# A change to a kernel

A Trainium2 kernel in raw Bass. Each change is traced through the code before it is run; then its result is given, and at the end why.

## The inputs

From the reference program:

~~~python
D_MODEL = 1024
BATCH = 1
SEQ = 512
DEPTH = 1
MEM_LEN = 256
FOX_HEADS = 8
FOX_HEAD_DIM = 64
DSA_HEADS = 8
DSA_HEAD_DIM = 64
IDX_HEADS = 8
IDX_DIM = 64
MEM_HEADS = 4
MEM_HEAD_DIM = 128
BRANCH_WIDTH = 512
N_BRANCHES = 3
D_FF = 2816
ROPE_THETA = 10000.0
Q_BLOCK = 128
TOPK_MAX = 256
EPS = 1e-6
SPLIT_SIZES = (
    BRANCH_WIDTH, BRANCH_WIDTH, BRANCH_WIDTH,
    FOX_HEADS,
    BRANCH_WIDTH, DSA_HEAD_DIM, DSA_HEAD_DIM,
    IDX_HEADS * IDX_DIM, IDX_DIM, IDX_HEADS,
    BRANCH_WIDTH,
    N_BRANCHES * D_MODEL,
)
SPLIT_POINTS = tuple(int(v) for v in np.cumsum(SPLIT_SIZES)[:-1])
D_IN = int(sum(SPLIT_SIZES))
D_MIX = D_MODEL
C_CONV = D_MIX // 2
C_POOL = D_MIX - C_CONV
CONV_HEADS = 8
CONV_WIDTH = 31
POOL_WINDOWS = (2, 4, 8, 16)
N_POOL_GROUPS = len(POOL_WINDOWS)
POOL_GROUP = C_POOL // N_POOL_GROUPS
D_IN_2 = 2 * C_CONV + C_POOL
D_FF_2 = ((8 * D_MODEL // 3 + 255) // 256) * 256
RMS_EPS = 1e-6
LN_EPS = 1e-5
_drawn_inputs = setup_inputs
def setup_inputs(seed=0):
    out = dict(first_inputs(seed))
    for name, value in second_inputs(seed + 1).items():
        if name != "x":
            out[name + "_2"] = value
    return out
def setup_inputs(seed=0):
    import zlib
    import numpy as np
    out = dict(_drawn_inputs(seed))
    spreads = {}
    factors = {'ffn1_norm': 4.72,
     'mix_norm': 4.511,
     'mem_norm': 8.0,
     'fox_q_norm': 8.0,
     'fox_k_norm': 8.0,
     'dsa_q_norm': 8.0,
     'dsa_k_norm': 8.0,
     'mem_q_norm': 8.0,
     'mem_k_norm': 8.0,
     'ffn2_norm': 6.614,
     'b_in_2': 38.186,
     'b_dw_2': 20.163,
     'ln_g_2': 84.683,
     'ln_b_2': 200.0,
     'g_mix_2': 8.0,
     's_pool_2': 8.0,
     'g_ffn_2': 8.0}
    for name, (base, spread) in spreads.items():
        noise = np.random.default_rng([zlib.crc32(name.encode()), seed]).standard_normal(out[name].shape)
        drawn = base * np.exp(spread * noise) if base else spread * noise
        out[name] = __import__('jax').numpy.asarray(drawn.astype(out[name].dtype))
    for name, factor in factors.items():
        out[name] = (out[name] * factor).astype(out[name].dtype)
    return out
~~~

## The kernel

This version passes the check below. Parts that the changes do not touch are left out, as marked.

~~~python
from contextlib import ExitStack
import numpy as np
import concourse.bass as bass
from concourse import mybir
ALU = mybir.AluOpType
ACT = mybir.ActivationFunctionType
F32 = mybir.dt.float32
F32R = mybir.dt.float32r
I32 = mybir.dt.int32
P = 128
D = 1024
S = 512
MEM = 256
DK = D // P
BW = 512
BK = BW // P
HEADS = 8
HD = 64
MHEADS = 4
FF = 2816
FC = FF // P
QB = S // P
TOPK = min(256, S // 4)
TAPS = 31
WINDOWS = (2, 4, 8, 16)
PADW = WINDOWS[-1]
EPS = 1e-6
LN_EPS = 1e-5
MASKED = -1.0e30
TAKEN = -3.0e38
TURN_RAD = float(2 * np.pi)
TURN_PARTS = (6.28125, 0.0019378662109375, -2.562999725341797e-06, 3.968374517882012e-09)
ROUNDER = 1.5 * 2.0 ** 23
PI_BELOW = 3.1415925
RING = 4
LEAD = 2
FIRST = ((0, slice(0, 2 * P)), (0, slice(2 * P, 4 * P)), (1, slice(0, 4 * P)), (0, slice(4 * P, 8 * P)),
         (1, slice(4 * P, 8 * P)))
FIRST_AT = (0, 2, 3, 4, 6)
DVE_LOWS = 4
WARM = 7
IN_STEPS = (["ik"] + ["fq"] * 4 + ["fk"] * 4 + ["iq", "mq", "iq", "dq"] + ["fv", "km", "vm", "dq"] * 3
            + ["fv", "km", "vm", "dk", "mq", "iq", "mq", "mq", "iq"])
GATES = 3 * DK
# ... lines 45 to 47 left out
U_IN = U_DN1 + N_DN
U_BR = U_IN + N_IN
U_WO = U_BR + N_BR
U_GU2 = U_WO + N_WO
# ... lines 52 to 56 left out
UNITS = U_DN3 + N_DN
STACK = 4
BLOCK = P // STACK
STACKED = (1, 2, 3)
CONV_BLOCKS = len(STACKED) * STACK
TAP_GROUPS = (TAPS + STACK) // STACK
VEC_COLS = {}
# ... lines 64 to 69 left out
NV = sum(n for _, n in VEC_COLS.values())
IN2_STEPS = ["a", "s"] * 4 + ["p"] * 4
WINDOW_OF = (3, 2, 1, 0)
CONV_AFTER = {6: 1, 8: 2, 9: 3}
FIRST_GROUP = {1: 2, 2: 0, 3: 0}
DVE_TAPS = {0: TAPS, 1: STACK * FIRST_GROUP[1] - 1}
STEP_TAPS = {"a": 5, "s": 5, "p": 0}
ITEMS = ([("idx", h, q, (q + 1) * P) for q in range(1, QB) for h in range(HEADS)]
# ... lines 78 to 80 left out
N_IDX = sum(it[0] == "idx" for it in ITEMS)
PAIRS, IDX_PAIRS = len(ITEMS) // 2, N_IDX // 2
TURN_LAG, WEIGH_LAG = 1, 2
ROUNDS = TOPK // 8
FLUSH = 3
FILLS = ([14, 14, 20] + [{"idx": 12, "fox": 10, "dsa": 10, "mem": 8}[ITEMS[2 * p][0]] for p in range(PAIRS)]
         + [0] * WEIGH_LAG)
GATE_MM = 3 * DK
POOL_HALF = [(k, m) for ks, ms in (((7, 6), (2, 3, 6, 7)), ((5, 4), (2, 3, 6, 7)), ((7, 6, 5, 4), (4, 5)),
                                   ((7, 6, 5, 4), (0, 1))) for k in ks for m in ms]
def gate_steps():
    done, out = 0, []
    for n, k in enumerate(FILLS):
        done += k
        while len(out) < GATES and done >= GATE_MM * (len(out) + 1):
            out.append(n - FLUSH)
    return out + [PAIRS + WEIGH_LAG - 1] * (GATES - len(out))
GATE_STEP = gate_steps()
LAST_READ = [next(n for n in range(len(FILLS)) if sum(FILLS[:n + 1]) >= GATE_MM * (GATES - 1) + 3 * k + 3) - FLUSH
             for k in range(DK)]
def build(nc, T):
    ctx = ExitStack()
    with ctx:
        base = [16512]
        def at(name, shape, dt, offset=None):
            size = int(np.prod(shape[1:])) * 4
            if offset is None:
                offset = base[0]
                base[0] += size + (-size) % 32
            return nc.alloc_sbuf_tensor_at(name, shape, dt, offset=offset)
# ... lines 111 to 155 left out
        ones = at("ones", [P, P], F32)
        bd = at("ones_by_head", [P, P], F32)
# ... lines 158 to 178 left out
        def v(name, c=0):
            o = VEC_COLS[name][0] + c
            return vec[:, o:o + 1]
        def gate_slot(g):
            if g < 15:
                return gates_own[:, g, :]
            if g < 19:
                return gates_late[:, g - 15, :]
            return gates_last[:, g - 19, :] if g < 23 else gates_end[:, 0, :]
# ... lines 188 to 193 left out
        bd_r = at("ones_by_head_rounded", [P, P], F32R, big + 27 * K2 + 1024)
        ones_r = at("ones_rounded", [P, P], F32R, big + 27 * K2 + 1536)
# ... lines 196 to 199 left out
        bank = [ctx.enter_context(nc.psum_tensor(f"bank{i}", [P, S], F32)) for i in range(8)]
        sems = {}
        def sem(name):
            if name not in sems:
                sems[name] = ctx.enter_context(nc.semaphore(name))
            return sems[name]
# ... lines 206 to 215 left out
        NORM = ("fq", "fk", "dk", "dq", "mq", "km")
        ROPE = ("iq", "ik", "dq", "dk")
        TURN = ("fv", "vm", "ik", "dk")
        INPUTS = ("ffn1", "mix", "ffn2", "mix2", "ffn3", "final")
        NORMS = ("ffn1", "mix", "mem", "ffn2", "mix2", "ln", "ffn3", "final")
        def fed(name, m):
            return INPUTS.index(name) * DK + m + 1
        def added(name, m):
            return fed(name, m) - DK
        def squares(name):
            return (DK - 1) + (POOL_SQUARES - 1) * (name == "final")
        def totalled(name):
            return (INPUTS.index(name) + 1) * (DK - 1) - (POOL_SQUARES - 1) * (name == "final")
        def nth(name):
            return NORMS.index(name) + 1
        def upto_step(steps, kinds, j):
            return sum(k in kinds for k in steps[:j + 1])
        def chunk_of(steps, j):
            return steps[:j].count(steps[j])
        def tokens(kind):
            return MEM if kind in ("km", "vm") else S
        def heads(kind):
            return 1 if kind in ("mq", "km") else 2
        def chunk_id(n):
            kind, hd = ITEMS[n][:2]
            return {"fox": hd // 2, "dsa": 4 + hd // 2, "mem": 8 + hd}[kind]
        heads_bank = bank[7]
        norm_banks = bank[2:4]
        def ends_chunk(p):
            return IDX_PAIRS <= p < PAIRS and (p == PAIRS - 1 or chunk_id(2 * p) != chunk_id(2 * p + 2))
        def chunk_home(c):
            return (fq, dq, mq)[c // 4][:, c % 4, :]
        def chunk_parts(c):
            return (och[:, c - 8, :], ocl[:, c - 8, :]) if c >= 8 else (xh[:, c, :], xl[:, c, :])
        SPLITS = {}
# ... lines 251 to 255 left out
        LAST = max(SPLITS) + 1
        POOL_SQUARES = 5
        MEM_STEP = 0
        SEARCH0 = HEADS // 2
        def gate_unit(g):
            return U_IN + len(IN_STEPS) + g
        def gates_at(n):
            return [g for g in range(GATES) if GATE_STEP[g] + 1 == n]
        def stacked_part(c, b, s):
            return stacked[s * BLOCK:(s + 1) * BLOCK, STACK * (c - 1) + b, TAPS - s:TAPS - s + S]
        def glu_part(c, b):
            return glu[b * BLOCK:(b + 1) * BLOCK, c, TAPS - 1:]
        block = ctx.enter_context(nc.Block())
        @block.sync
        def _(sp):
            def first_x(m):
                sp.dma_start(h[:, m, :], T["x_t"][:, m, :]).then_inc(sem(f"x_loaded{m}"), 16)
            def constant(dst, src):
                sp.dma_start(dst[:, :], T[src]).then_inc(sem("constants_loaded"), 16)
            def first_weights(part):
                u, cols = FIRST[part]
                sp.dma_start(raw[:, u, cols], T["weights"][u, :, cols]
                             ).then_inc(raw_loaded[u] if part >= 3 else sem(f"first_raw{part}"), 16)
# ... lines 279 to 290 left out
            constant(ident, "identity")
            constant(ones, "ones")
            sp.dma_start(raw[:, 3, :], T["weights"][3]).then_inc(raw_loaded[3], 16)
            constant(bd, "ones_by_head")
            constant(cmask, "causal_mask")
            sp.dma_start(pos[:, :], T["positions"]).then_inc(sem("positions_loaded"), 16)
            def weights(first, end):
                with sp.Fori(first, end) as i:
                    for s in range(RING):
                        sp.wait_ge(unit_done, i * RING + (s - RING + 1))
                        sp.dma_start(raw[:, s, :], T["weights"][bass.ds(i * RING + s, 1)].rearrange("a p n -> p (a n)")
                                     ).then_inc(raw_loaded[s], 16)
# ... lines 303 to 318 left out
        def _(pool):
            def low_part(u, i=None):
                pool.wait_ge(high_done, u + 1 if i is None else i * RING + (u + 1))
                pool.tensor_tensor(wl[:, u % RING, :], raw[:, u % RING, :], wh[:, u % RING, :].bitcast(F32),
                                   ALU.subtract).then_inc(low_done, 1)
            def low_parts(first, end):
                start, stop = -(-first // RING), end // RING
                for u in range(first, start * RING):
                    low_part(u)
                with pool.Fori(start, stop) as i:
                    for s in range(RING):
                        low_part(s, i)
                for u in range(stop * RING, end):
                    low_part(u)
            added_up = [0]
            def add_square(total, square):
                pool.tensor_tensor(total, total, square, ALU.add).then_inc(sem("squares_added"), 1)
                added_up[0] += 1
                pool.wait_ge(sem("squares_added"), added_up[0])
            def add_squares(name):
                for m in range(1, POOL_SQUARES):
                    pool.wait_ge(sem("input_square"), fed(name, m))
                    add_square(tiles[0][:, :], tiles[m][:, :])
            pool.wait_ge(sem("first_low"), len(FIRST) + DVE_LOWS - 2)
            pool.sem_inc(low_done, DVE_LOWS)
            pool.wait_ge(sem("squares_totalled"), DK - 1)
            low_parts(DVE_LOWS, U_IN + 2)
            for j in range(2, len(IN_STEPS) + 2):
                low_part(U_IN + j)
                m = j - MEM_STEP - 4
                if 1 <= m < DK:
                    pool.wait_ge(sem("mem_square"), m + 1)
                    add_square(mem_in[:, 0, :], mem_in[:, m, :])
                i = j - 2
                if IN_STEPS[i] in NORM:
                    k, n = upto_step(IN_STEPS, NORM, i), tokens(IN_STEPS[i])
                    pool.wait_ge(sem("in_square_high"), k)
                    pool.tensor_tensor(sq_low[k % 2][:, 0:n], sq_in[k % 2][:, 0:n], sq_high[k % 2][:, 0:n].bitcast(F32),
                                       ALU.subtract).then_inc(sem("in_square_low"), 1)
            for g in range(GATES):
                low_part(gate_unit(g) + 2)
                pool.wait_ge(sem("gates_out"), g + 1)
                pool.tensor_tensor(gate_slot(g), gate_slot(g), rstd[:, :], ALU.mult).then_inc(sem("gates_scaled"), 1)
            low_parts(U_BR + 2, U_GU2 + 2)
            low_parts(U_GU2 + 2, U_IN2 + 2)
            low_parts(U_IN2 + 2, U_GU3 + 2)
            low_parts(U_GU3 + 2, UNITS)
            add_squares("final")
        @block.tensor
        def _(pe):
            def products(out, u, k, rh, rl, start, stop):
                w = slice(k * P, (k + 1) * P)
                pe.matmul(out, wh[:, u % RING, w], rh, start=start, stop=False)
                pe.matmul(out, wl[:, u % RING, w], rh, start=False, stop=False)
                return pe.matmul(out, wh[:, u % RING, w], rl, start=False, stop=stop)
            def project(u, out, rh, rl, low_at, n=S, inside=None, behind=None, low=low_done, then=None):
                pe.wait_ge(low, low_at)
                for k in range(DK):
                    mm = products(out, u, k, rh[:, k, 0:n], rl[:, k, 0:n], k == 0, k == DK - 1)
                    if k == DK - 1:
                        mm.then_inc(unit_done, 1)
                    if k == behind:
                        inside()
                    if then and k == behind + 3:
                        then()
            def spread_unit(u, rh, rl, low_at, first=(), held=(None,)):
                pe.wait_ge(low_done, low_at)
                for m in first or range(DK):
                    if first and m == held[0]:
                        pe.wait_ge(sem(held[1]), held[2])
                    mm = products(bank[m][:, :], u, m, rh, rl, bool(first), False)
                mm.then_inc(unit_done, 1)
            def spread_last(name, u, first, second):
                pe.wait_ge(low_done, u + 2)
                for m in range(DK):
                    mm = products(bank[m][:, :], u, m, *first, False, False)
                    if m == DK - 1:
                        mm.then_inc(unit_done, 1)
                    mm = products(bank[m][:, :], u + 1, m, *second, False, True)
                    mm.then_inc(sem(f"{name}_gathered") if m < DK - 1 else unit_done, 1)
            def pair_start(name, u0, out0, out1):
                for k in range(DK + 3):
                    for unit, out, c in ((u0, out0, k), (u0 + 1, out1, k - 3)):
# ... lines 402 to 406 left out
                        else:
                            for part, (of, cols) in enumerate(FIRST):
                                if of == unit and cols.start == c * P:
                                    pe.wait_ge(sem("first_low"), part + 1)
                        if unit == u0:
                            pe.wait_ge(sem("input_low"), fed(name, c))
                            if c == 0 and name != "ffn1":
                                pe.wait_ge(sem("residual_added"), added(name, 1))
                        mm = products(out, unit, c, xh[:, c, :], xl[:, c, :], c == 0, c == DK - 1)
                        if c == DK - 1:
                            mm.then_inc(unit_done, 1)
            def sums(name):
                if name == "ffn1":
                    pe.wait_ge(sem("constants_loaded"), 16 * 4)
                pe.wait_ge(sem("squares_totalled"), totalled(name))
                for b in range(QB):
                    mm = pe.matmul(bank[4][:, b:b + 1], tiles[0][:, b * P:(b + 1) * P], ones[:, 0:1],
                                   start=True, stop=True)
                mm.then_inc(sem("norm_sum"), 1)
            def spread_factor(name):
                pe.wait_ge(sem("norm_inverse"), nth(name))
                for b in range(QB):
                    mm = pe.matmul(bank[5][:, b * P:(b + 1) * P], root[:, 1, b:b + 1].to_broadcast([P, P]),
                                   ident[:, :], start=True, stop=True)
                mm.then_inc(sem("norm_spread"), 1)
# ... lines 432 to 461 left out
            def stepped(fill):
                n_steps = len(IN_STEPS)
                for j in range(2, n_steps + FLUSH):
                    if j == 2:
                        pair_start("mix", U_IN, proj[0][:, :], proj[1][:, :])
                    if j < n_steps:
                        n = tokens(IN_STEPS[j])
                        if j >= 3:
                            pe.wait_ge(sem("in_taken"), j - 2)
                        if IN_STEPS[j] == "km" and chunk_of(IN_STEPS, j) == 0:
                            pe.wait_ge(sem("mem_low"), DK)
                        rh, rl = (mem_h, mem_l) if n == MEM else (xh, xl)
# ... lines 474 to 480 left out
                    for i in ((0, 1) if j == 2 else (j - 1,)):
# ... lines 482 to 484 left out
                        if kind in NORM:
                            k = upto_step(IN_STEPS, NORM, i)
                            if k == 1:
                                pe.wait_ge(sem("ones_rounded"), 2)
                            pe.wait_ge(sem("in_square_low"), k)
                            if k > 2:
                                pe.wait_ge(sem("in_normed"), k - 2)
                            group = (bd_r if heads(kind) == 2 else ones_r)[:, :]
                            pe.matmul(norm_banks[k % 2][:, 0:n], group, sq_high[k % 2][:, 0:n], start=True, stop=False)
                            pe.matmul(norm_banks[k % 2][:, 0:n], group, sq_low[k % 2][:, 0:n], start=False, stop=True
# ... lines 495 to 514 left out
                    if j == MEM_STEP + 11:
                        pe.wait_ge(sem("squares_added"), squares("mem"))
                        for b in range(MEM // P):
                            mm = pe.matmul(bank[6][:, b:b + 1], mem_in[:, 0, b * P:(b + 1) * P], ones[:, 0:1],
                                           start=True, stop=True)
                        mm.then_inc(sem("norm_sum"), 1)
# ... lines 521 to 531 left out
            def gate_products():
                for g in range(GATES):
                    u = gate_unit(g)
                    if g == 0:
                        pe.wait_ge(sem("in_taken"), len(IN_STEPS))
                    for k in range(DK):
                        for part in range(3):
                            if k == 0 and part == 0:
                                pe.wait_ge(low_done, u + 1)
                                if g >= 2:
                                    pe.wait_ge(sem("gates_out"), g - 1)
                            w = slice(k * P, (k + 1) * P)
                            mm = pe.matmul(bank[g % 2][:, :], (wl if part == 1 else wh)[:, u % RING, w],
                                           (xl if part == 2 else xh)[:, k, :],
                                           start=(k == 0 and part == 0), stop=(k == DK - 1 and part == 2))
                            if k == DK - 1 and part == 2:
                                mm.then_inc(unit_done, 1)
                            elif g == GATES - 1 and part == 2:
                                mm.then_inc(sem("input_read"), 1)
                            yield
            filler = gate_products()
            def fill(n):
                for _ in range(n):
                    next(filler, None)
            stepped(fill)
            def score_operands(n):
                kind, hd, q, ext = ITEMS[n]
                lo = HD * (hd % 2)
                if kind == "mem":
                    return mq[:, hd, q * P:(q + 1) * P], km[:, hd, 0:MEM]
                a = {"idx": iq, "fox": fq, "dsa": dq}[kind]
                left = a[lo:lo + HD, hd // 2, q * P:(q + 1) * P]
                right = (fk[lo:lo + HD, hd // 2, 0:ext] if kind == "fox"
                         else (ki if kind == "idx" else kd)[lo:lo + HD, 0:ext])
                return left, right
            def scores(p):
                kind, _, _, ext = ITEMS[2 * p]
                for n in (2 * p, 2 * p + 1):
                    if 3 <= n < N_IDX + 3:
                        pe.wait_ge(sem("relu_done"), n - 2)
                    elif n >= N_IDX + 3:
                        pe.wait_ge(sem("shifted"), n - 2 - N_IDX)
                parts = 1 if kind == "mem" or ext == P else 2
                size = ext // parts
                for part in range(parts):
                    for n in (2 * p, 2 * p + 1):
# ... lines 578 to 580 left out
                        mm = pe.matmul(score_banks[n % 3][:, cols], left, right[:, cols], start=True,
                                       stop=not (kind == "fox" and last))
                        if last and kind != "fox":
                            mm.then_inc(sem("scores"), 1)
                if kind == "fox":
# ... lines 586 to 588 left out
            def turn(p):
                for n in (2 * p, 2 * p + 1):
                    s = n - N_IDX
                    pe.wait_ge(sem("probs"), s + 1)
                    if s >= 2:
                        pe.wait_ge(sem("turned_out"), s - 1)
                    for b in range(ITEMS[n][3] // P):
                        mm = pe.transpose(bank[5 + s % 2][:, b * P:(b + 1) * P], soft[n % 4][:, b * P:(b + 1) * P],
                                          ident[:, :])
                    mm.then_inc(sem("turned"), 1)
            def weigh_block(n, b):
                kind, hd, q, ext = ITEMS[n]
                lo, hi = (0, P) if kind == "mem" else (HD * (hd % 2), HD * (hd % 2) + HD)
                val = {"fox": lambda: fv[:, b, hd * HD:(hd + 1) * HD], "dsa": lambda: dv[:, b, :],
                       "mem": lambda: vm[:, b, hd * P:(hd + 1) * P]}[kind]()
                mm = pe.matmul(heads_bank[lo:hi, q * P:(q + 1) * P], val, probs_t[n % 2][:, b * P:(b + 1) * P],
                               start=(b == 0), stop=(b == ext // P - 1))
                if b == ext // P - 1:
                    mm.then_inc(sem("weighed"), 1)
# ... lines 608 to 619 left out
                        weigh_block(n, b)
                        weigh_block(n + 1, b)
            pe.wait_ge(sem("in_taken"), len(IN_STEPS))
            pe.wait_ge(sem("in_normed"), upto_step(IN_STEPS, NORM, 99))
            pe.wait_ge(sem("in_roped"), upto_step(IN_STEPS, ROPE, 99))
            pe.wait_ge(sem("in_turned_out"), upto_step(IN_STEPS, TURN, 99))
            pe.wait_ge(sem("shared_keys"), 32)
            pe.wait_ge(sem("mask_rounded"), 1)
            def branch(m, n):
                if n == 0 and m >= 2:
                    pe.wait_ge(sem("branches_read"), m - 1)
                if n == 2 and m == 0:
                    pe.wait_ge(sem("heads_out"), 11)
                for k in range(BK):
                    b = (m * 3 + n) * BK + k
                    if b % DK == 0:
                        pe.wait_ge(low_done, U_BR + b // DK + 1)
                    if m == 0:
                        pe.wait_ge(sem("out_split"), n * BK + k + 1)
                    rh, rl, o = ((xh, xl, 0), (xh, xl, 4), (och, ocl, 0))[n]
                    mm = products(bank[3 * (m % 2) + n][:, :], U_BR + b // DK, b % DK,
                                  rh[:, o + k, :], rl[:, o + k, :], k == 0, k == BK - 1)
                    if b % DK == DK - 1:
                        mm.then_inc(unit_done, 1)
                    elif n == 2 and k == BK - 1:
                        mm.then_inc(sem("branches_even"), 1)
            for p in range(PAIRS + WEIGH_LAG):
                if p < PAIRS:
                    scores(p)
                if p == PAIRS + WEIGH_LAG - 1:
                    for _ in filler:
                        pass
                    pe.wait_ge(sem("gates_out"), GATES - 1)
                    branch(0, 0)
                if p - WEIGH_LAG >= IDX_PAIRS:
                    weigh(p - WEIGH_LAG)
                fill(FILLS[FLUSH + p])
                if IDX_PAIRS <= p - TURN_LAG < PAIRS:
                    turn(p - TURN_LAG)
            pe.wait_ge(sem("shifted"), len(ITEMS) - N_IDX)
            pe.wait_ge(sem("turned_out"), len(ITEMS) - N_IDX)
            pe.wait_ge(sem("gates_out"), GATES)
            for m in range(DK):
                for n in range(3):
                    if m or n:
                        branch(m, n)
            pe.wait_ge(sem("branches_read"), DK - 1)
            for f in range(N_WO - 2):
                pe.wait_ge(sem("merged_low"), f + 1)
                spread_unit(U_WO + f, mgh[:, f, :], mgl[:, f, :], U_WO + f + 1,
                            first=(6, 7, 0, 1, 2, 3, 4, 5) if f == 0 else (), held=(3, "branches_read", DK))
            pe.wait_ge(sem("merged_low"), DK)
            spread_last("wo", U_WO + N_WO - 2, (mgh[:, DK - 2, :], mgl[:, DK - 2, :]), (mgh[:, DK - 1, :], mgl[:, DK - 1, :]))
            gate_up("g2", "ffn2", U_GU2)
            down("g2", "ffn2", U_DN2)
            def conv_taps(c):
                pe.wait_ge(sem(f"stacked_low{c}"), 16 * STACK * STACK // 2)
                pe.wait_ge(sem(f"stacked_high{c}"), 16 * STACK * STACK // 2)
                if c == 1:
                    pe.wait_ge(sem("diagonals_built"), 1)
                if c == 2:
# ... lines 681 to 690 left out
            def pool_map(i):
                if i == 0:
                    pe.wait_ge(sem("pool_weights_loaded"), 16)
                pe.wait_ge(sem("pooled"), i + 1)
                if i == 1:
                    pe.wait_ge(sem("taps_summed"), 2)
                if i >= 2:
                    pe.wait_ge(sem("pool_out"), i - 1)
                pe.matmul(maps[i % 2][:, :], wpool[:, WINDOW_OF[i], :], pooled[i][:, :], start=True, stop=True
                          ).then_inc(sem("pool_mapped"), 1)
            def ln_sums():
                pe.wait_ge(sem("taps_summed"), 2)
                pe.wait_ge(sem("taps_merged"), 1)
                pe.wait_ge(sem("conv_done"), 2)
                pe.wait_ge(sem("in2_taken"), len(IN2_STEPS) - 2)
                for c in range(4):
                    mm = pe.matmul(bank[0][:, :], ones[:, :], conv[:, c, :], start=(c == 0), stop=(c == 3))
                mm.then_inc(sem("ln_summed"), 1)
            def pool_half(first, end):
                for b in range(first, end):
# ... lines 711 to 713 left out
                    if m in (2, 4, 0):
                        pe.wait_ge(sem("mixed_low"), DK - k)
                    if m == 4 and k == 7:
                        pe.wait_ge(sem("pool_out"), 4)
                    if m == 0 and k == 7:
                        pe.wait_ge(sem("ln_scaled"), 4)
                    mm = products(bank[m][:, :], u, b % DK, wo2_high[:, k, :], wo2_low_pool[:, k - 4, :], k == 7, False)
# ... lines 721 to 743 left out
            for b in range(QB):
                mm = pe.matmul(bank[1][:, b:b + 1], ln_sq[0][:, b * P:(b + 1) * P], ones[:, 0:1],
                               start=True, stop=True)
            mm.then_inc(sem("norm_sum"), 1)
# ... lines 748 to 766 left out
        def _(act):
            def high(u, i=None):
                wait, trip = (lambda c: c) if i is None else (lambda c: i * 4 + c), u // RING + 1
                act.wait_ge(raw_loaded[u % RING], 16 * trip if i is None else i * 16 + 16 * trip)
                if u >= RING or i is not None:
                    act.wait_ge(unit_done, wait(u - RING + 1))
                act.copy(wh[:, u % RING, :], raw[:, u % RING, :]).then_inc(high_done, 1)
            def after(u, i=None):
                if u + LEAD < UNITS:
                    high(u + LEAD, i=i)
            def feed_high(gain, m):
                act.activation(xh[:, m, :], h[:, m, :], ACT.Copy, scale=v(gain, m)).then_inc(sem("input_high"), 1)
            def feed_square(m):
                act.activation(tiles[m][:, :], h[:, m, :], ACT.Square).then_inc(sem("input_square"), 1)
            def feed_chunk(name, gain, m):
                if gain:
                    feed_high(gain, m)
                feed_square(m)
            def feed_root(name, src, n=QB, count=D, bias=0):
                act.wait_ge(sem("norm_sum"), nth(name))
                act.activation(root[:, 0, 0:n], src[:, 0:n], ACT.Sqrt, bias=eps[:, bias:bias + 1], scale=1.0 / count
                               ).then_inc(sem("norm_root"), 1)
            def feed(name, gain, u_last):
                after(u_last)
                for m in range(DK):
                    act.wait_ge(sem("residual_added"), added(name, m))
                    feed_chunk(name, gain, m)
            def take_gates(n, cast=True):
                for g in gates_at(n):
                    if cast:
                        after(gate_unit(g))
                    act.wait_ge(unit_done, gate_unit(g) + 1)
                    act.copy(gate_slot(g), bank[g % 2][:, :]).then_inc(sem("gates_out"), 1)
# ... lines 800 to 862 left out
            def gate_up(name, feed_name, u0):
                def pair(i):
                    for c in range(2):
                        if u0 or i is not None:
                            after(u0 + 2 * c, i)
                        if c == 0 and i is None:
                            if u0:
                                after(u0 + 1)
# ... lines 871 to 873 left out
                        act.activation(tiles[c][:, :], tiles[c][:, :], ACT.Silu).then_inc(sem(f"{name}_silu"), 1)
                        if i is not None or (u0 and c):
                            after(u0 + 2 * c + 1, i)
                        act.wait_ge(sem(f"{name}_act"), one)
# ... lines 878 to 883 left out
            def rotary_tables():
                act.wait_ge(sem("angles"), 1)
                act.activation(turns[:, :], ang[:, :], ACT.Abs).then_inc(sem("act_own"), 1)
                act.activation(sin[:, :], ang[:, :], ACT.Sin).then_inc(sem("sine"), 1)
                act.wait_ge(sem("act_own"), 1)
                act.activation(cos[:, :], turns[:, :], ACT.Sin, bias=eps[:, 2:3], scale=-1.0
                               ).then_inc(sem("sine"), 1)
# ... lines 891 to 930 left out
            def bias(hd):
                act.dma_start(fbias[hd % 4][:, :], T["forget_sums"][hd, :].partition_broadcast(P)
                              ).then_inc(sem(f"bias_loaded{hd % 4}"), 16)
# ... lines 934 to 939 left out
            def take_turned(p):
                for n in (2 * (p - TURN_LAG), 2 * (p - TURN_LAG) + 1):
                    s, ext = n - N_IDX, ITEMS[n][3]
                    act.wait_ge(sem("turned"), s + 1)
                    if s >= 2:
                        act.wait_ge(sem("weighed"), s - 1)
                    act.copy(probs_t[s % 2][:, 0:ext], bank[5 + s % 2][:, 0:ext]).then_inc(sem("turned_out"), 1)
            for p in range(LAST):
# ... lines 948 to 950 left out
                for n in (2 * p, 2 * p + 1):
# ... lines 952 to 958 left out
                    elif n < len(ITEMS):
                        kind, hd, q, ext = ITEMS[n]
                        c = n % 4
                        act.wait_ge(sem("shifted"), n - N_IDX + 1)
                        if kind == "fox" and q == 0 and hd in (2, 4):
                            bias(hd + 2)
                            bias(hd + 3)
# ... lines 966 to 978 left out
                                       ).then_inc(sem("probs"), 1)
                for c in SPLITS.get(p, ()):
                    act.wait_ge(sem("heads_out"), c + 1)
                    if c < DK - 1:
                        act.wait_ge(sem("input_read"), c + 1)
                    elif c == DK - 1:
                        act.wait_ge(unit_done, U_BR)
                    else:
                        act.wait_ge(sem("out_split"), 8)
                    act.copy(chunk_parts(c)[0], chunk_home(c)).then_inc(sem("out_high"), 1)
                if p == PAIRS:
                    for g in gates_at(p):
                        after(gate_unit(g))
                    after(U_BR)
            def sigmoids(m):
                for n in range(3):
                    g = gate_slot(n * DK + m)
                    act.activation(g, g, ACT.Sigmoid).then_inc(sem("gate_ready"), 1)
            act.wait_ge(sem("gates_scaled"), GATES)
            sigmoids(0)
            after(U_BR + 1)
            sigmoids(1)
            for u in range(U_BR, U_BR + N_BR):
                if u >= U_BR + 2:
                    after(u)
                for m in range(DK):
                    if U_BR + (12 * m + 11) // DK == u:
                        act.wait_ge(sem("merge_summed"), m + 1)
                        act.copy(mgh[:, m, :], tiles[3 + m % 2][:, :]).then_inc(sem("merged_high"), 1)
                        if m + 2 < DK:
                            sigmoids(m + 2)
            for u in range(U_WO, U_GU2 - 1):
                after(u)
            feed("ffn2", "ffn2_norm", U_GU2 - 1)
            gate_up("g2", "ffn2", U_GU2)
            down(U_DN2, ((wpool[:, :, :], "pool_weights", "pool_weights_loaded"),))
            feed("mix2", "g_mix_2", U_IN2 - 1)
            def stack(c):
                act.wait_ge(sem("glu_done"), c + 1)
                for b in range(STACK // 2, STACK):
                    for s in range(STACK):
                        act.dma_start(stacked_part(c, b, s), glu_part(c, b)).then_inc(sem(f"stacked_high{c}"), 16)
            def take_conv(c):
                act.wait_ge(sem("taps_gathered"), c)
                act.activation(conv[:, c, :], conv_bank[:, :], ACT.Identity, bias=v("b_dw_2", c)
                               ).then_inc(sem("conv_done"), 1)
            def map_out(i):
                g = WINDOW_OF[i]
                act.wait_ge(sem("pool_mapped"), i + 1)
                act.activation(ymix_pool[:, g, :], maps[i % 2][:, :], ACT.Copy, scale=v("s_pool_2", g)
                               ).then_inc(sem("pool_out"), 1)
            def map_high(i):
                g = WINDOW_OF[i]
                act.wait_ge(sem("pool_out"), i + 1)
                act.copy(wo2_high[:, 4 + g, :], ymix_pool[:, g, :]).then_inc(sem("mixed_high"), 1)
            def take_map(i):
                map_out(i)
                map_high(i)
            for j, kind in enumerate(IN2_STEPS):
                c = chunk_of(IN2_STEPS, j)
                if not (j and IN2_STEPS[j - 1] == "s" and chunk_of(IN2_STEPS, j - 1) in STACKED):
                    after(U_IN2 + j)
                if j == 0:
# ... lines 1042 to 1082 left out
        def _(dve):
            owned = [0]
            def own(ins):
                owned[0] += 1
                ins.then_inc(sem("dve_own"), 1)
                dve.wait_ge(sem("dve_own"), owned[0])
            def low(name, gain, m):
                dve.wait_ge(sem("input_high"), fed(name, m))
                dve.scalar_tensor_tensor(out=xl[:, m, :], in0=h[:, m, :], scalar=v(gain, m),
                                         in1=xh[:, m, :].bitcast(F32), op0=ALU.mult, op1=ALU.subtract
                                         ).then_inc(sem("input_low"), 1)
            def inverse(name, n=QB):
                dve.wait_ge(sem("norm_root"), nth(name))
                dve.reciprocal(root[:, 1, 0:n], root[:, 0, 0:n]).then_inc(sem("norm_inverse"), 1)
            def total_squares(name):
                for m in range(1, DK):
                    dve.wait_ge(sem("input_square"), fed(name, m))
                    if name == "ffn1" and m == 5:
                        dve.wait_ge(high_done, 4)
                        first_low(3, slice(0, DK * P))
                    dve.tensor_tensor(tiles[0][:, :], tiles[0][:, :], tiles[m][:, :], ALU.add
                                      ).then_inc(sem("squares_totalled"), 1)
                    dve.wait_ge(sem("squares_totalled"), totalled(name) - (DK - 1) + m)
            def total_last_squares():
                for i, m in enumerate((*range(POOL_SQUARES + 1, DK), 0)):
                    if m:
                        dve.wait_ge(sem("input_square"), fed("final", m))
                    else:
                        dve.wait_ge(sem("squares_added"), squares("final"))
                    total = tiles[POOL_SQUARES] if m else tiles[0]
                    dve.tensor_tensor(total[:, :], tiles[POOL_SQUARES][:, :], tiles[m][:, :], ALU.add
                                      ).then_inc(sem("squares_totalled"), 1)
                    dve.wait_ge(sem("squares_totalled"), totalled("final") - (DK - POOL_SQUARES) + i + 1)
            def factor(name):
                total_squares(name)
                inverse(name)
                dve.wait_ge(sem("norm_spread"), nth(name))
                dve.tensor_copy(rstd[:, :], bank[5][:, :]).then_inc(sem(f"{name}_factor"), 1)
                dve.wait_ge(sem(f"{name}_factor"), 1)
            def feed(name, gain, gathered, u_last, share, parts=True):
                for m in range(DK):
                    if m < DK - 1:
                        dve.wait_ge(sem(f"{gathered}_gathered"), m + 1)
                    else:
                        dve.wait_ge(unit_done, u_last + 1)
                    dve.scalar_tensor_tensor(out=h[:, m, :], in0=bank[m][:, :], scalar=share,
                                             in1=h[:, m, :], op0=ALU.mult, op1=ALU.add
                                             ).then_inc(sem("residual_added"), 1)
                    if parts and m:
                        low(name, gain, m - 1)
                if parts:
                    low(name, gain, DK - 1)
# ... lines 1135 to 1155 left out
            def stepped():
                n_steps = len(IN_STEPS)
                for j in range(n_steps + FLUSH):
# ... lines 1159 to 1171 left out
                    i = j - 1
                    if 0 <= i < n_steps and IN_STEPS[i] in TURN:
                        kind, n, c = IN_STEPS[i], tokens(IN_STEPS[i]), chunk_of(IN_STEPS, i)
                        k = upto_step(IN_STEPS, TURN, i)
# ... lines 1176 to 1190 left out
                    i = j - 2
                    if 0 <= i < n_steps and IN_STEPS[i] in NORM:
                        kind, n, c = IN_STEPS[i], tokens(IN_STEPS[i]), chunk_of(IN_STEPS, i)
                        m = HD if kind == "dk" else P
# ... lines 1195 to 1203 left out
                    i = j - 3
                    if i >= 0 and IN_STEPS[i] in ROPE:
                        k, kind, c = upto_step(IN_STEPS, ROPE, i), IN_STEPS[i], chunk_of(IN_STEPS, i)
                        m = HD if kind in ("dk", "ik") else P
# ... lines 1208 to 1214 left out
                    i = j - 1
                    if 0 <= i < n_steps and IN_STEPS[i] in NORM:
                        k, n = upto_step(IN_STEPS, NORM, i), tokens(IN_STEPS[i])
                        dve.wait_ge(sem("in_rooted"), k)
# ... lines 1219 to 1242 left out
            def first_low(u, cols):
                dve.tensor_tensor(wl[:, u, cols], raw[:, u, cols], wh[:, u, cols].bitcast(F32), ALU.subtract
                                  ).then_inc(sem("first_low"), 1)
# ... lines 1246 to 1264 left out
                own(dve.tensor_scalar(v(name), v(name), scale, None, ALU.mult))
            dve.wait_ge(sem("positions_loaded"), 16)
            own(dve.tensor_copy(turns[:, :], pos[:, :]))
            own(dve.tensor_scalar(ang[:, :], turns[:, :], v("inv_freq"), None, ALU.mult))
            own(dve.tensor_scalar(turns_raw[:, :], ang[:, :], 1.0 / TURN_RAD, ROUNDER, ALU.mult, ALU.add))
            own(dve.tensor_scalar(turns[:, :], turns_raw[:, :], -ROUNDER, None, ALU.add))
            for part in TURN_PARTS:
                own(dve.scalar_tensor_tensor(out=ang[:, :], in0=turns[:, :], scalar=-part, in1=ang[:, :],
                                             op0=ALU.mult, op1=ALU.add))
            dve.tensor_scalar(ang[:, :], ang[:, :], PI_BELOW, -PI_BELOW, ALU.min, ALU.max
                              ).then_inc(sem("angles"), 1)
            dve.wait_ge(sem("sine"), 2)
            for to in range(0, P, HD):
                half = slice(to, to + HD // 2)
                dve.tensor_scalar(sin[half, :], sin[half, :], -1.0, None, ALU.mult).then_inc(sem("sine_signed"), 1)
            feed("mix", "mix_norm", "g1", U_IN - 1, 0.5)
            factor("mix")
            dve.wait_ge(sem("sine_signed"), P // HD)
            dve.tensor_copy(bd_r[:, :], bd[:, :]).then_inc(sem("ones_rounded"), 1)
            dve.tensor_copy(ones_r[:, :], ones[:, :]).then_inc(sem("ones_rounded"), 1)
            stepped()
            def kept(q):
                return sel[:, sel_at[q]:sel_at[q] + (q + 1) * P]
            def search(r):
                q, r = 1 + r // ROUNDS, r % ROUNDS
                own(dve.max(mx8[:, :], kept(q)))
                own(dve.match_replace(kept(q), mx8[:, :], kept(q), TAKEN))
                if r == ROUNDS - 1:
                    own(dve.tensor_scalar(kept(q), kept(q), TAKEN / 2, MASKED, ALU.is_gt, ALU.mult))
            def shift(n):
                kind, hd, q, ext = ITEMS[n]
                s, c = n - N_IDX, n % 4
                if kind == "fox":
                    add = fbias[hd % 4][:, 0:ext]
                    dve.wait_ge(sem(f"bias_loaded{hd % 4}"), 16 * (hd // 4 + 1))
# ... lines 1300 to 1308 left out
            def normalise(n):
                ext, s, c = ITEMS[n][3], n - N_IDX, n % 4
                dve.wait_ge(sem("exped"), s + 1)
                if s >= 4:
                    dve.wait_ge(sem("probs"), s - 3)
                dve.reciprocal(stat[:, 2, c:c + 1], stat[:, 1, c:c + 1]).then_inc(sem("sum_inverse"), 1)
# ... lines 1315 to 1319 left out
            for p in range(LAST + 1):
# ... lines 1321 to 1333 left out
                for n in (2 * p, 2 * p + 1):
                    if N_IDX <= n < len(ITEMS):
                        normalise(n)
                for c in pending:
                    dve.wait_ge(sem("out_high"), c + 1)
                    hi, lo_ = chunk_parts(c)
                    dve.tensor_tensor(lo_, chunk_home(c), hi.bitcast(F32), ALU.subtract
                                      ).then_inc(sem("out_split"), 1)
                pending = SPLITS.get(p, ())
            def merge_low(m):
                dve.wait_ge(sem("merged_high"), m + 1)
                dve.tensor_tensor(mgl[:, m, :], tiles[3 + m % 2][:, :], mgh[:, m, :].bitcast(F32), ALU.subtract
                                  ).then_inc(sem("merged_low"), 1)
            for m in range(DK):
                dve.wait_ge(sem("gate_ready"), 3 * (m + 1))
                if m % 2:
                    dve.wait_ge(unit_done, U_BR + (12 * m + 11) // DK + 1)
                else:
                    dve.wait_ge(sem("branches_even"), m // 2 + 1)
                for n in range(3):
                    ins = dve.tensor_tensor(tiles[n][:, :], bank[3 * (m % 2) + n][:, :], gate_slot(n * DK + m),
                                            ALU.mult)
                ins.then_inc(sem("branches_read"), 1)
                dve.wait_ge(sem("branches_read"), m + 1)
                own(dve.tensor_tensor(tiles[0][:, :], tiles[0][:, :], tiles[1][:, :], ALU.add))
                if m >= 2:
                    dve.wait_ge(sem("merged_low"), m - 1)
                dve.tensor_tensor(tiles[3 + m % 2][:, :], tiles[0][:, :], tiles[2][:, :], ALU.add
                                  ).then_inc(sem("merge_summed"), 1)
                merge_low(m)
            feed("ffn2", "ffn2_norm", "wo", U_GU2 - 1, 1.0)
            factor("ffn2")
            gate_up("g2", U_GU2)
            dve.wait_ge(unit_done, U_DN2 + 18)
            own(dve.tensor_tensor(ident_stack[:, :], ident[:, 0:BLOCK], ident[:, BLOCK:2 * BLOCK], ALU.add))
# ... lines 1369 to 1416 left out
            def merge():
                dve.wait_ge(sem("taps_summed"), 2)
                dve.wait_ge(sem("taps_gathered"), 1)
                dve.tensor_tensor(conv[:, 1, :], conv[:, 1, :], conv_bank[:, :], ALU.add).then_inc(sem("taps_merged"), 1)
            def pool_low(i):
                g = WINDOW_OF[i]
                dve.wait_ge(sem("mixed_high"), i + 1)
                dve.tensor_tensor(wo2_low_pool[:, g, :], ymix_pool[:, g, :], wo2_high[:, 4 + g, :].bitcast(F32), ALU.subtract
                                  ).then_inc(sem("mixed_low"), 1)
# ... lines 1426 to 1454 left out
            def add_ln_square(c):
                dve.wait_ge(sem("ln_square"), c + 1)
                dve.tensor_tensor(ln_sq[0], ln_sq[0], ln_sq[c], ALU.add).then_inc(sem("ln_squares_added"), 1)
                dve.wait_ge(sem("ln_squares_added"), c)
# ... lines 1459 to 1489 left out
def column_units(w):
    n = w.shape[1] // P
    return w.reshape(DK, P, n, P).transpose(2, 1, 0, 3).reshape(n, P, DK * P)
def row_units(w):
    return w.reshape(-1, P, D)
def gate_up_units(gate, up):
    g, u = column_units(gate), column_units(up)
    return np.stack([g, u], axis=1).reshape(-1, P, DK * P)
def mixed_units(w):
    b = w.reshape(DK, P, DK, P).transpose(0, 2, 1, 3)
    pools = np.stack([b[k, m] for k, m in POOL_HALF]).reshape(4, DK, P, P).transpose(0, 2, 1, 3)
    return np.concatenate([pools.reshape(4, P, DK * P), row_units(w[:BW])])
def in_units(w, w_mem):
    sizes = (BW, BW, BW, HEADS, BW, HD, HD, BW, HD, HEADS, BW, 3 * D)
    fq, fk, fv, ff, dq, dk, dv, iq, ik, iw, mq, g = np.split(w, np.cumsum(sizes)[:-1], axis=1)
    pad = np.zeros((D, P - HD - 2 * HEADS), w.dtype)
    cols = {"ik": np.concatenate([ik, ff, iw, pad], axis=1), "dk": np.concatenate([dk, dv], axis=1),
            "iq": iq, "fq": fq, "fk": fk, "fv": fv, "dq": dq, "mq": mq, "km": w_mem[:, :BW], "vm": w_mem[:, BW:]}
    units = {k: column_units(x) for k, x in cols.items()}
    steps = [units[k][IN_STEPS[:j].count(k)] for j, k in enumerate(IN_STEPS)]
    return np.concatenate([np.stack(steps), column_units(g)])
def branch_units(w):
    b = w.reshape(3, BK, P, DK, P).transpose(3, 0, 1, 2, 4).reshape(-1, P, P)
    return b.reshape(N_BR, DK, P, P).transpose(0, 2, 1, 3).reshape(N_BR, P, DK * P)
def pair_units(w):
    u = column_units(w)
    order = [x for c in range(4) for x in (c, 4 + c)] + [8 + g for g in WINDOW_OF]
    return u[order]
def by_chunk(x):
    return np.ascontiguousarray(x.T.reshape(DK, P, -1).transpose(1, 0, 2))
def vectors(a):
    out = np.zeros((P, NV), np.float32)
    def put(name, cols):
        o, n = VEC_COLS[name]
        out[:, o:o + n] = cols
# ... lines 1525 to 1527 left out
    for name in ("fox_q_norm", "fox_k_norm", "dsa_q_norm", "dsa_k_norm"):
        put(name, np.tile(a[name][0], 2)[:, None])
# ... lines 1530 to 1538 left out
    put("inv_freq", np.tile(inverse_frequencies(), 4)[:, None])
# ... lines 1540 to 1542 left out
def inverse_frequencies():
    return np.float32(10000.0) ** (-np.arange(0, HD, 2, dtype=np.float32) / np.float32(HD))
def constants():
    i = np.arange(P)
    ident = np.eye(P, dtype=np.float32)
    by_head = (i[:, None] // HD == i[None, :] // HD).astype(np.float32)
    mask = np.zeros((P, S), np.float32)
    mask[:, S - P:] = np.where(i[None, :] <= i[:, None], 0.0, MASKED)
    tri = np.ones((P, S), np.float32)
    tri[:, :P] = i[:, None] <= i[None, :]
    return {"identity": ident, "ones": np.ones((P, P), np.float32), "ones_by_head": by_head,
            "causal_mask": mask, "triangle": tri}
def kernel(**inputs):
# ... lines 1556 to 1575 left out
    T = {n: nc.dram_tensor(n, x.shape, mybir.dt.from_np(x.dtype), kind="ExternalInput").ap()
         for n, x in arrays.items()}
    T["out_t"] = nc.dram_tensor("out_t", (P, DK, S), F32, kind="ExternalOutput").ap()
    T["forget_sums"] = nc.dram_tensor("forget_sums", (HEADS, S), F32, kind="Internal").ap()
# ... lines 1580 to 1584 left out
~~~

## The check

Each version is built for the chip and then run in the instruction-level simulator with its race detector on. The run must end, and the outputs must be finite and agree with the reference within bounds. A version can fail by a data race, a semaphore race, a deadlock, NaN or inf, wrong values, a read of memory that it has not written, or a refusal by the build. The simulator fills memory that was never written with NaN and refuses most reads of bytes that still belong to an earlier tile.

## Change 1, to the kernel above

~~~diff
--- before.py
+++ after.py
@@ -357,9 +357,12 @@
                                        ALU.subtract).then_inc(sem("in_square_low"), 1)
             for g in range(GATES):
                 low_part(gate_unit(g) + 2)
+                if g == GATES - 1:
+                    pool.wait_ge(sem("out_split"), 12)
+                    low_part(U_BR + 2)
                 pool.wait_ge(sem("gates_out"), g + 1)
                 pool.tensor_tensor(gate_slot(g), gate_slot(g), rstd[:, :], ALU.mult).then_inc(sem("gates_scaled"), 1)
-            low_parts(U_BR + 2, U_GU2 + 2)
+            low_parts(U_BR + 3, U_GU2 + 2)
             low_parts(U_GU2 + 2, U_IN2 + 2)
             low_parts(U_IN2 + 2, U_GU3 + 2)
             low_parts(U_GU3 + 2, UNITS)
@@ -632,14 +635,14 @@
                     pe.wait_ge(sem("heads_out"), 11)
                 for k in range(BK):
                     b = (m * 3 + n) * BK + k
-                    if b % DK == 0:
+                    if b % DK == 0 or (m, n, k) == (1, 0, 0):
                         pe.wait_ge(low_done, U_BR + b // DK + 1)
                     if m == 0:
                         pe.wait_ge(sem("out_split"), n * BK + k + 1)
                     rh, rl, o = ((xh, xl, 0), (xh, xl, 4), (och, ocl, 0))[n]
                     mm = products(bank[3 * (m % 2) + n][:, :], U_BR + b // DK, b % DK,
                                   rh[:, o + k, :], rl[:, o + k, :], k == 0, k == BK - 1)
-                    if b % DK == DK - 1:
+                    if (b % DK == DK - 1 and b != 2 * DK - 1) or (m, n, k) == (0, 2, BK - 1):
                         mm.then_inc(unit_done, 1)
                     elif n == 2 and k == BK - 1:
                         mm.then_inc(sem("branches_even"), 1)
@@ -659,10 +662,11 @@
             pe.wait_ge(sem("shifted"), len(ITEMS) - N_IDX)
             pe.wait_ge(sem("turned_out"), len(ITEMS) - N_IDX)
             pe.wait_ge(sem("gates_out"), GATES)
-            for m in range(DK):
+            for m, n in ((0, 1), (1, 0), (0, 2), (1, 1), (1, 2)):
+                branch(m, n)
+            for m in range(2, DK):
                 for n in range(3):
-                    if m or n:
-                        branch(m, n)
+                    branch(m, n)
             pe.wait_ge(sem("branches_read"), DK - 1)
             for f in range(N_WO - 2):
                 pe.wait_ge(sem("merged_low"), f + 1)
@@ -991,10 +995,10 @@
                         after(gate_unit(g))
                     after(U_BR)
             def sigmoids(m):
+                act.wait_ge(sem("gates_scaled"), 2 * DK + m + 1)
                 for n in range(3):
                     g = gate_slot(n * DK + m)
                     act.activation(g, g, ACT.Sigmoid).then_inc(sem("gate_ready"), 1)
-            act.wait_ge(sem("gates_scaled"), GATES)
             sigmoids(0)
             after(U_BR + 1)
             sigmoids(1)
@@ -1277,11 +1281,11 @@
             for to in range(0, P, HD):
                 half = slice(to, to + HD // 2)
                 dve.tensor_scalar(sin[half, :], sin[half, :], -1.0, None, ALU.mult).then_inc(sem("sine_signed"), 1)
+            dve.tensor_copy(bd_r[:, :], bd[:, :]).then_inc(sem("ones_rounded"), 1)
+            dve.tensor_copy(ones_r[:, :], ones[:, :]).then_inc(sem("ones_rounded"), 1)
             feed("mix", "mix_norm", "g1", U_IN - 1, 0.5)
             factor("mix")
             dve.wait_ge(sem("sine_signed"), P // HD)
-            dve.tensor_copy(bd_r[:, :], bd[:, :]).then_inc(sem("ones_rounded"), 1)
-            dve.tensor_copy(ones_r[:, :], ones[:, :]).then_inc(sem("ones_rounded"), 1)
             stepped()
             def kept(q):
                 return sel[:, sel_at[q]:sel_at[q] + (q + 1) * P]
@@ -1346,10 +1350,10 @@
                                   ).then_inc(sem("merged_low"), 1)
             for m in range(DK):
                 dve.wait_ge(sem("gate_ready"), 3 * (m + 1))
-                if m % 2:
+                if m % 2 or m == 0:
                     dve.wait_ge(unit_done, U_BR + (12 * m + 11) // DK + 1)
                 else:
-                    dve.wait_ge(sem("branches_even"), m // 2 + 1)
+                    dve.wait_ge(sem("branches_even"), m // 2)
                 for n in range(3):
                     ins = dve.tensor_tensor(tiles[n][:, :], bank[3 * (m % 2) + n][:, :], gate_slot(n * DK + m),
                                             ALU.mult)
~~~

### Trace

1. The hunks, in order.
   - Pool: at g = 23 it adds a wait on `out_split` 12 and `low_part(U_BR + 2)` (reads `raw`, `wh`; writes `wl`; increments `low_done`). The later range starts at `U_BR + 3`.
   - PE `branch`: an extra `low_done` wait at (1,0,0). The `unit_done` increment leaves b = 15 and goes to (0,2,3), which loses its `branches_even` increment.
   - PE order: (0,1), (1,0), (0,2), (1,1), (1,2), then m = 2..7. Banks 1, 3, 2, 4, 5.
   - ACT `sigmoids(m)`: waits for `gates_scaled` 17 + m in place of one wait for 24.
   - DVE: the copies into `bd_r` and `ones_r` move before `feed("mix", ...)` and `factor("mix")`.
   - DVE merge: m = 0 waits on `unit_done`; even m waits on `branches_even` m // 2.

2. Pool, unit numbers. `IN_STEPS` has 1+4+4+4+12+9 = 34 entries, so `gate_unit(23)` is U_IN+57 = U_BR−1. At g = 22 Pool makes low U_BR, at g = 23 it makes U_BR+1, then U_BR+2, and the range continues at U_BR+3. No unit is skipped or doubled. The `wl` slot of U_BR+2 last held U_BR−2. `high_done` U_BR+3 follows `act.wait_ge(unit_done, wait(u - RING + 1))` with value U_BR−1, so PE has finished that unit. The slot is free.

3. Can the new `out_split` 12 wait close a cycle? The `FILLS` add up to 48 + 12·12 + 16·10 + 16·10 + 8·8 = 576 = 24·24, if the left-out ITEMS give the usual 12, 16, 16 and 8 pairs. Then gate 23 ends at p = PAIRS−1. `branch(0, 0)` needs `low_done` U_BR+1, given at g = 22, and out_split 4. The last `weigh` follows it. Chunk 7 needs `unit_done` U_BR, already met. high(U_BR+1) and high(U_BR+2) are issued by ACT at `p == PAIRS`, from `after(gate_unit(g))` and `after(U_BR)`. Nothing printed on the path to out_split 12 needs gate 23 scaled or low U_BR+3. No cycle appears.

4. PE block counts, b = (3m+n)·4+k.
   - (0,1): b 4..7, unit U_BR; b = 7 brings `unit_done` to U_BR+1.
   - (1,0): b 12..15, unit U_BR+1; waits low_done U_BR+2, no increment.
   - (0,2): b 8..11, unit U_BR+1; (0,2,3) brings U_BR+2, after both users of that unit.
   - (1,1), (1,2): b 16..23, unit U_BR+2; waits low_done U_BR+3; b = 23 brings U_BR+3.
   
   The Trainium skill's tensor-engine page says MATMULs start and complete in program order, so the single increment covers (1,0) too. The SP refill of that ring slot and the `wh` rewrite stay safe.

5. Operands of the reordered branches. (1,0) reads chunks 0..3, split and observed in branch(0,0). (1,1) reads chunks 4..7, observed in (0,1). (1,2) reads `och`, `ocl`, observed in (0,2). Banks 1 to 5 are entered only after `shifted`, `turned_out` and `gates_out` reach their totals. Bank 7 holds the heads and is not entered. Closed.

6. DVE merge counts. m = 0 waits U_BR + 11//8 + 1 = U_BR+2, which is exactly (0,2,3). m = 1 waits U_BR+3. Even branches 2, 4, 6 increment `branches_even` to 1, 2, 3, and the waits are 1, 2, 3. Matched. m = 6 needs 3, met at b = 83 with 83 % 8 = 3, which takes the `elif`.

7. ACT sigmoids. m = 0 touches gates 0, 8, 16, so count 17 suffices; m = 7 touches 7, 15, 23 and waits 24. Each Q7 core is strict FIFO according to the Trainium skill's tensor-engine page, so the count covers the earlier gates. Does the removed full wait expose `after(U_BR + 1)`? high(U_BR+3) waits unit_done U_BR, and PE took low_done for that unit before using it, so Pool's read is over. The late scaling of gate 23 touches its own slot and `rstd`; `rstd` is next written in `factor("ffn2")`, past gate_ready 24. Whether `mgh` shares bytes with those cannot be read from the printed lines.

8. The moved copies: is the source there? `bd` and `ones` are loaded by SP. `sums("ffn1")` has PE wait for `constants_loaded` 64 before the first norm sum. If DVE's `factor("ffn1")` sits in the left-out lines before the rotary work, as `gate_up` of g1 requires, DVE has observed it through norm_spread. Both copies are legal: SBUF to SBUF, fp32 to fp32r. PE's `ones_rounded` 2 wait still covers the read.

9. The moved copies: is the destination free? `bd_r` sits at `big + 27 * K2 + 1024` and `ones_r` at `big + 27 * K2 + 1536`, 512 bytes each, which ends a slot if K2 is 2048. These are placed by offset in a reused area. Formerly both writes followed `feed("mix", ..., U_IN - 1, 0.5)`, whose last trip waits `unit_done` U_IN: every matmul of the first down projection had ended. Now the nearest printed waits are `sine` 2 (ACT), `angles`-side `dve_own` and `positions_loaded`. None says anything about PE's reads in the first down projection.

10. Who uses that area during the first down projection? Down takes 22 row units, each feeding all eight banks, so all 22 gated chunks must be kept first, as high and low: 44 slots of 2 KiB if both parts are stored. SBUF from 16512 to 224 KiB is 212864 bytes, about 103.9 slots. `raw`, `wh`, `wl` take 24, `h` 8, `xh` and `xl` 16, `tiles` at least 8: at least 56 if distinct. At most about 47.9 remain, so 44 slots of gated operands and a separate `big` of at least 28 slots cannot coexist. The 28th slot of `big` very probably holds a gated operand, such as a low part of an early chunk. The exact addresses are in left-out lines.

11. Is there other support for the overlap? In the second block the code has `dve.wait_ge(unit_done, U_DN2 + 18)`, so DVE does need PE progress through a down projection before reusing such an area. The moved copies have no counterpart. PE reads its down operands while DVE runs the rotary arithmetic, so a write to that slot and PE's reads of it have no semaphore between them. In practice PE may have passed that chunk or not; the detector needs only the missing order. A wait hidden just before the vector scaling could close this; none is printed.

12. Weighing. The branch reorder, both counter changes, the Pool wait and the staged sigmoids agree in number. The fault met first is the early write of `bd_r` and `ones_r` into the shared area while the first down projection may still read it. The removed cover is `feed("mix")`'s unit_done U_IN wait. The forecast is a data race between DVE and PE, with doubt left because the address map is not printed.

Verdict before the run: it fails with a data race (chance of passing: 37 in 100).

### Result

The version failed with a data race.

~~~text
RaceCondition: Single-core race (core 0)
READ(hidden_low_56) without proper synchronization with prior op WRITE(ones_by_head_rounded_126) which is DVE instruction #133, but this READ is only synchronized with DVE instructions through #130.
Prior Instruction I-8319 : DVE TensorCopy out=[dt.float32r@ones_by_head_rounded_126_set:[[128, 128], [1, 128]]] in=[dt.float32@ones_by_head_90_set:[[128, 128], [1, 128]]]  update:S[ones_rounded]++1
Current Instruction I-1150 :  PE Matmult out=[dt.float32@bank0_set:[[512, 128], [1, 512]]] in=[dt.float32r@hidden_low_56_set:R[PE_tmp_1148][[11264, 128], [1, 512]], dt.float32r@weights_high_51_set+1024:[[4096, 128], [1, 128]]] start_tensor_calc=False stop_tensor_calc=False tile_size=(128, 128) tile_position=(0, 0) 
~~~

## Trying a fix

Steps 9 and 10 found this fault: DVE #133, the copy into `ones_by_head_rounded_126`, meets PE's down-projection read of `hidden_low_56` into `bank0_set`, ordered only through #130. Both copies can use `feed("mix", ...)`'s final `unit_done` wait; placed right behind it, they still precede `factor("mix")`.

~~~diff
--- before.py
+++ after.py
@@ -1282,7 +1282,7 @@
                 half = slice(to, to + HD // 2)
                 dve.tensor_scalar(sin[half, :], sin[half, :], -1.0, None, ALU.mult).then_inc(sem("sine_signed"), 1)
+            feed("mix", "mix_norm", "g1", U_IN - 1, 0.5)
             dve.tensor_copy(bd_r[:, :], bd[:, :]).then_inc(sem("ones_rounded"), 1)
             dve.tensor_copy(ones_r[:, :], ones[:, :]).then_inc(sem("ones_rounded"), 1)
-            feed("mix", "mix_norm", "g1", U_IN - 1, 0.5)
             factor("mix")
             dve.wait_ge(sem("sine_signed"), P // HD)
~~~

The last trip of `feed` waits for `unit_done` U_IN, which the final down matmul raises, so every PE read of `hidden_low_56` precedes both copies. The `ones_rounded` count stays 2. The copies now precede `factor("mix")`, which is safe unless an unprinted tile used there shares their bytes. The reordered branches and staged sigmoids have not been reached by a clean run, so an overlap hidden in the address map remains the main doubt. Chance of passing: 80 in 100.

The patched version passed the check.

The run confirms that no race remains once both copies follow `feed("mix", ...)`; the patched version was not run on a chip. The patch cures the fault. It gives up the copies' place ahead of `feed`, but keeps them ahead of `factor("mix")`. The try left open whether an unprinted tile used there shares their bytes; the check met no such conflict. The other hunks passed together; none was tested alone.

## Why change 1 failed

The rule is that a write to bytes placed by offset in a reused area has to be ordered after every other engine's reads of the old contents. It comes from the code's offsets and waits and from the overlap in the message; the Trainium skill's overview calls unsynchronised access to the same memory a real hazard. Before the change, the `unit_done` wait for U_IN in the last trip of `feed("mix", ...)` protected the two copies.

On a chip, copies that beat the read replace low parts for tokens 256 to 511 with ones and zeros, giving wrong values (not run).

The trace in hindsight. The forecast was right. Step 9 decided it, and it holds: it named the `unit_done` U_IN cover that the move removes. Step 10 reached the overlap by a space estimate: 212864 bytes are 103.9 slots, while 56 + 44 + 28 would need 128. The message confirms a low part as the victim. Step 8 guessed at the left-out place of `factor("ffn1")`, and step 10 at the layout. The `FILLS` sum of 576 in step 3 assumed left-out ITEMS. The patched version keeps the Pool wait, the PE reorder, both count changes and the staged sigmoids, so the doubts of steps 3 and 7 are settled for the simulator only.

To carry over. When a write to a buffer placed by offset in a reused area moves ahead of a call, list the waits inside that call and ask which engine's reads of the old contents they covered.
